# A change to a kernel

A Trainium2 kernel in Tile. Each change is traced through the code before it is run; then its result is given, and at the end why.

## The inputs

From the reference program:

~~~python
D_MODEL = 1024
BATCH = 1
SEQ = 512
DEPTH = 1
GRID_W = 64
CTX_LEN = 256
N_HEADS = 4
D_KEY = D_MODEL // 2
D_VAL = D_MODEL
HEAD_K = D_KEY // N_HEADS
HEAD_V = D_VAL // N_HEADS
DECAY_RANK = 16
DECAY_TAU = 16.0
CHUNK = 64
D_CONV = D_MODEL
CONV_W = 3
D_FF = ((-(-8 * D_MODEL // 3)) + 255) // 256 * 256
EPS = 1e-6
IN_SPLITS = (D_KEY, D_KEY, D_VAL, D_VAL, 2 * DECAY_RANK, D_CONV, D_CONV, D_CONV, D_MODEL, D_MODEL)
N_IN = sum(IN_SPLITS)
kernel_name = "hybrid_gla_shortconv_dit_block"
_drawn_inputs = setup_inputs
def setup_inputs(seed: int = 0) -> dict:
    key = jax.random.key(seed)
    ks = jax.random.split(key, 20)
    nrm = lambda k, shape, s: jax.random.normal(k, shape, jnp.float32) * s
    return {
        "x": nrm(ks[0], (BATCH, SEQ, D_MODEL), 1.0),
        "c": nrm(ks[1], (BATCH, D_MODEL), 1.0),
        "ctx": nrm(ks[2], (BATCH, CTX_LEN, D_MODEL), 1.0),
        "c_ctx": nrm(ks[3], (D_MODEL,), 1.0),
        "w_ada": nrm(ks[4], (DEPTH, D_MODEL, 6 * D_MODEL), 0.5 * D_MODEL ** -0.5),
        "b_ada": nrm(ks[5], (DEPTH, 6 * D_MODEL), 0.01),
        "g_mix": 1.0 + nrm(ks[6], (DEPTH, D_MODEL), 0.02),
        "w_in": nrm(ks[7], (DEPTH, D_MODEL, N_IN), D_MODEL ** -0.5),
        "w_dec_up": nrm(ks[8], (DEPTH, 2, DECAY_RANK, D_KEY), DECAY_RANK ** -0.5),
        "b_dec": nrm(ks[9], (DEPTH, 2, D_KEY), 0.1),
        "g_head": 1.0 + nrm(ks[10], (DEPTH, HEAD_V), 0.02),
        "w_gla_out": nrm(ks[11], (DEPTH, D_VAL, D_MODEL), D_VAL ** -0.5),
        "w_conv": nrm(ks[12], (DEPTH, CONV_W, D_CONV), CONV_W ** -0.5),
        "w_conv_out": nrm(ks[13], (DEPTH, D_CONV, D_MODEL), D_CONV ** -0.5),
        "w_mix_out": nrm(ks[14], (DEPTH, D_MODEL, D_MODEL), D_MODEL ** -0.5),
        "g_ffn": 1.0 + nrm(ks[15], (DEPTH, D_MODEL), 0.02),
        "w_ffn_in": nrm(ks[16], (DEPTH, D_MODEL, 2 * D_FF), D_MODEL ** -0.5),
        "w_ffn_out": nrm(ks[17], (DEPTH, D_FF, D_MODEL), D_FF ** -0.5),
        "g_final": 1.0 + nrm(ks[18], (D_MODEL,), 0.02),
    }
def setup_inputs(seed=0):
    import zlib
    import numpy as np
    out = dict(_drawn_inputs(seed))
    spreads = {}
    factors = {'ctx': 14.554,
     'c_ctx': 22.611,
     'b_ada': 4.45,
     'g_mix': 6.622,
     'w_dec_up': 3.214,
     'b_dec': 64.0,
     'g_head': 176.717,
     'g_ffn': 64.0,
     'g_final': 23.818}
    for name, (base, spread) in spreads.items():
        noise = np.random.default_rng([zlib.crc32(name.encode()), seed]).standard_normal(out[name].shape)
        drawn = base * np.exp(spread * noise) if base else spread * noise
        out[name] = __import__('jax').numpy.asarray(drawn.astype(out[name].dtype))
    for name, factor in factors.items():
        out[name] = (out[name] * factor).astype(out[name].dtype)
    return out
~~~

## The kernel

This version passes the check below. Parts that the changes do not touch are left out, as marked.

~~~python
from contextlib import ExitStack
import concourse.bass as bass
import concourse.tile as tile
from concourse import mybir
from concourse._compat import with_exitstack
from concourse.masks import make_identity
F32 = mybir.dt.float32
F32R = mybir.dt.float32r
BF16 = mybir.dt.bfloat16
U8 = mybir.dt.uint8
AF = mybir.ActivationFunctionType
ALU = mybir.AluOpType
PSUM = bass.MemoryType.PSUM
P = 128
D = 1024
KT = D // P
T = 512
TC = 256
NT = T // P
NC_ = TC // P
H = 4
HV = 256
CH = 64
DFF = 2816
FT = DFF // P
EPS = 1e-6
INV_TAU = 1.0 / 16.0
# ... lines 28 to 34 stand in the diff
                 w_ffn_in, w_ffn_out, g_final, out):
    nc = tc.nc
    x, ctxt, out = x[0], ctxt[0], out[0]
    w_ada, w_in, w_gla_out, w_conv_out, w_mix_out = (w[0] for w in (w_ada, w_in, w_gla_out, w_conv_out, w_mix_out))
    w_ffn_in, w_ffn_out = w_ffn_in[0], w_ffn_out[0]
    cst = ctx.enter_context(tc.tile_pool(name="cst", bufs=1))
    wp = ctx.enter_context(tc.tile_pool(name="wp", bufs=3))
# ... lines 42 to 49 stand in the diff
        return ep.tile(list(shape), dt, tag="ux", name=name, bufs=NX)
    def bank(name, shape=(P, 512)):
        return ps.tile(list(shape), F32, tag="ps", name=name, bufs=3)
    def gbank(name, shape=(P, 512)):
        return ps.tile(list(shape), F32, tag="pg", name=name, bufs=5)
    def f32(ap):
        return ap.bitcast(F32)
    def split(src, hi, lo):
        nc.scalar.copy(hi, src)
        nc.vector.tensor_sub(lo, src, f32(hi))
    def raw_unit(src, name):
        a, b = src.shape[0] // P, src.shape[1]
        r = wp.tile([P, a, b], F32, tag="raw", name=f"r_{name}", bufs=4)
        nc.sync.dma_start(r, src.rearrange("(a p) b -> p a b", p=P))
        return r
    def split_raw(r, name):
        shp = list(r.shape)
        hi = wp.tile(shp, F32R, tag="whi", name=f"h_{name}", bufs=4)
        lo = wp.tile(shp, F32R, tag="wlo", name=f"l_{name}", bufs=4)
        split(r, hi, lo)
        return hi, lo
    class Slab:
        def __init__(self, w, c0, n, name, k0=0, k1=KT):
            per = 1024 // n
            self.u = []
            for k in range(k0, k1, per):
                e = min(k + per, k1)
                hl = split_raw(raw_unit(w[k * P:e * P, c0:c0 + n], f"{name}_{k}"), f"{name}_{k}")
                self.u += [(hl, i) for i in range(e - k)]
            self.k0 = k0
        def at(self, k, cs):
            (hi, lo), i = self.u[k - self.k0]
            return hi[:, i, cs], lo[:, i, cs]
    def mm3(o, a, b, start, stop):
# ... lines 84 to 95 stand in the diff
    zeros = cst.tile([P, T], BF16, name="zeros")
    nc.vector.memset(zeros, 0.0)
    masks = []
    for d in range(2):
        m = u2(f"m{d}")
        s = 1 if d == 0 else -1
        nc.gpsimd.memset(m, 1.0)
        nc.gpsimd.affine_select(out=m[:, :P], in_=m[:, :P], compare_op=ALU.is_ge, fill=0.0, base=0,
                                pattern=[[s, P]], channel_multiplier=-s)
        mk = cst.tile([P, NT, P], U8, name=f"mask{d}")
# ... lines 106 to 182 stand in the diff
        for k in range(KT):
            mm3(o[:, lo:lo + n], slab.at(k, slice(j * P, (j + 1) * P)),
                (rhs[k][0][:, lo:lo + n], rhs[k][1][:, lo:lo + n]), k == 0, k == KT - 1)
        return o
    wdu = cst.tile([P, 512], F32R, name="wdu")
    wraw = u2("wraw")
    whi_ = u2("wdhi", F32R)
    for d in range(2):
        for r in range(4):
            nc.sync.dma_start(wraw[d * 64 + r * 16:d * 64 + r * 16 + 16, :], w_dec_up[0, d])
    nc.vector.tensor_copy(whi_, wraw)
    for d in range(2):
        a = d * 64
        nc.vector.tensor_copy(wdu[a:a + 32, :], f32(whi_)[a:a + 32, :])
        nc.vector.tensor_sub(wdu[a + 32:a + 64, :], wraw[a + 32:a + 64, :], f32(whi_)[a + 32:a + 64, :])
    ddT = cst.tile([P, TC + T], F32R, name="ddT")
    gp = tc.alloc_tile_pool(name="gp", bufs=1)
    og = []
    def g3(name, bufs, dt=F32, tag="g3"):
        return gp.tile([P, TC + T], dt, tag=tag, name=name, bufs=bufs)
    TP = []
    for d in range(2):
        t = gp.tile([P, NT, P], F32, name=f"TP{d}")
        nc.vector.memset(t, 0.0)
        TP.append(t)
    for hd in range(H):
        n = HV + 32 if hd == 0 else HV
        units = []
        per = 1024 // n
        for k in range(0, KT, per):
            e = min(k + per, KT)
            r = wp.tile([P, e - k, n], F32, tag="raw", name=f"r_v{hd}_{k}", bufs=4)
            nc.sync.dma_start(r[:, :, :HV], w_in[k * P:e * P, CV + hd * HV:CV + (hd + 1) * HV].rearrange("(a p) b -> p a b", p=P))
            if hd == 0:
                nc.sync.dma_start(r[:, :, HV:], w_in[k * P:e * P, CD:CD + 32].rearrange("(a p) b -> p a b", p=P))
            hi, lo = split_raw(r, f"v{hd}_{k}")
            units += [(hi[:, i, :], lo[:, i, :]) for i in range(e - k)]
        v = []
        for i in range(NC_ + NT):
            o = bank(f"v{hd}_{i}")
            for k in range(KT):
                a = hc[k] if i < NC_ else h[k]
                j = (i if i < NC_ else i - NC_) * P
                a = (a[0][:, j:j + P], a[1][:, j:j + P])
                mm3(o[:, :n], a, units[k], k == 0, k == KT - 1)
            t = gp.tile([P, HV], F32, tag="v", name=f"v{hd}_{i}", bufs=12)
            nc.scalar.copy(t, o[:, :HV])
            v.append(t)
            if hd == 0:
                st = gp.tile([P, 2, 2, 2, 16], F32, tag="st", name=f"st{i}", bufs=2)
                ddr = o[:, HV:HV + 32].rearrange("p (d r) -> p d r", d=2)
                ddh = gp.tile([P, 2, 16], F32R, tag="ddh", name=f"ddh{i}", bufs=2)
                nc.vector.tensor_copy(ddh, ddr)
                for m in range(2):
                    nc.vector.tensor_copy(st[:, :, m, 0, :], f32(ddh))
                    nc.vector.tensor_sub(st[:, :, m, 1, :], ddr, f32(ddh))
                tp = bank(f"ddt{i}")
                nc.tensor.transpose(tp[:, :P], st.rearrange("p a b c d -> p (a b c d)"), ident)
                nc.vector.tensor_copy(ddT[:, i * P:(i + 1) * P], tp[:, :P])
        r = []
        for q in range(2):
            t = wp.tile([P, 4, 256], F32, tag="raw", name=f"r_kq{hd}_{q}", bufs=4)
            nc.sync.dma_start(t[:, :, 0:P], w_in[q * 512:(q + 1) * 512, CK + hd * P:CK + (hd + 1) * P].rearrange("(a p) b -> p a b", p=P))
            nc.sync.dma_start(t[:, :, P:], w_in[q * 512:(q + 1) * 512, CQ + hd * P:CQ + (hd + 1) * P].rearrange("(a p) b -> p a b", p=P))
            r.append(split_raw(t, f"kq{hd}_{q}"))
        kq = Slab.__new__(Slab)
        kq.u, kq.k0 = [(r[k // 4], k % 4) for k in range(KT)], 0
        kT = g3(f"kT{hd}", 2, tag="kT")
        o = proj(kq, 0, f"kc{hd}", rhs=hc, n=TC)
        nc.scalar.copy(kT[:, :TC], o[:, :TC])
        o = proj(kq, 0, f"kl{hd}")
        nc.scalar.copy(kT[:, TC:], o)
        o = proj(kq, 1, f"q{hd}")
        qT = gp.tile([P, T], F32, tag="qT", name=f"qT{hd}", bufs=2)
        nc.vector.tensor_scalar_mul(qT, o, QSCALE)
        oacc = []
        for i in range(2):
            oacc.append(gbank(f"o{hd}{i}", (P, 2, HV)))
            nc.tensor.matmul(oacc[i].rearrange("p s c -> p (s c)"), zeros[:, :P], zeros, start=True, stop=False)
        t1s, las = [], []
        for d in range(2):
            bd = vec[:, R_BD + d * H + hd:R_BD + d * H + hd + 1]
            nbd = nbdec[:, d * H + hd:d * H + hd + 1]
            t1, la = g3(f"t1_{hd}{d}", 4), g3(f"la_{hd}{d}", 4)
            for (o0, n_) in ((0, TC), (TC, T)):
                z = gbank(f"z{hd}{d}{o0}")
                nc.tensor.matmul(z[:, :n_], wdu[d * 64:(d + 1) * 64, hd * P:(hd + 1) * P], ddT[d * 64:(d + 1) * 64, o0:o0 + n_],
                                 start=True, stop=True)
                nc.scalar.activation(t1[:, o0:o0 + n_], z[:, :n_], AF.Abs, bias=bd)
                nc.scalar.activation(la[:, o0:o0 + n_], z[:, :n_], AF.Relu, bias=nbd, scale=-1.0)
            nc.scalar.activation(t1, t1, AF.Exp, scale=-1.0)
            t1s.append(t1)
            las.append(la)
        for d in range(2):
            nc.scalar.activation(t1s[d], t1s[d], AF.Ln, bias=1.0)
            nc.vector.tensor_add(las[d], las[d], t1s[d])
        for d in range(2):
            la = las[d]
            b = g3(f"b_{hd}{d}", 4)
            if d == 0:
                nc.vector.tensor_tensor_scan(b, smask, la, 0.0, ALU.mult, ALU.add)
                mid, last = CH // 2 - 1, CH - 1
                first_half, second_half = 0, 1
            else:
                nc.vector.tensor_tensor_scan(b[:, ::-1], smask, la[:, ::-1], 0.0, ALU.mult, ALU.add)
# ... lines 288 to 290 left out
            NCH = (TC + T) // CH
            NLC = T // CH
            lat = bc[:, TC // CH:, :]
            X1 = gp.tile([P, NLC, CH], F32, tag="g2", name=f"X1_{hd}{d}", bufs=6)
            nc.vector.tensor_tensor(X1, lat, lat[:, :, mid:mid + 1].broadcast_to([P, NLC, CH]), ALU.subtract)
            k2 = g3(f"k2_{hd}{d}", 4)
            k2c = k2.rearrange("p (n c) -> p n c", c=CH)
            nc.vector.tensor_tensor(k2c, bc, bc[:, :, last:last + 1].broadcast_to([P, NCH, CH]), ALU.subtract)
            q1 = gp.tile([P, T], F32, tag="g2", name=f"q1_{hd}{d}", bufs=6)
            k1 = gp.tile([P, T], F32, tag="g2", name=f"k1_{hd}{d}", bufs=6)
            q2 = gp.tile([P, T], F32, tag="g2", name=f"q2_{hd}{d}", bufs=6)
            X1f = X1.rearrange("p n c -> p (n c)")
            nc.scalar.activation(q1, X1f, AF.Exp, scale=-INV_TAU)
            nc.scalar.activation(k1, X1f, AF.Exp, scale=INV_TAU)
            nc.scalar.activation(q2, b[:, TC:], AF.Exp, scale=-INV_TAU)
            nc.scalar.activation(k2, k2, AF.Exp, scale=INV_TAU)
            ed = sm.tile([P, NCH], F32, tag="ed", name=f"ed{hd}{d}")
            nc.scalar.activation(ed, bc[:, :, last], AF.Exp, scale=-INV_TAU)
            nc.vector.tensor_mul(q1, q1, qT)
            nc.vector.tensor_mul(k1, k1, kT[:, TC:])
            nc.vector.tensor_mul(q2, q2, qT)
            nc.vector.tensor_mul(k2, k2, kT)
            F = gbank(f"F{hd}{d}", (P, NT, P))
            nc.tensor.matmul(F.rearrange("p s c -> p (s c)"), zeros[:, :P], zeros, start=True, stop=True)
            HC = CH // 2
            for s_ in range(NT):
                for c_ in range(2):
                    for hf in range(2):
                        ko = c_ * CH + hf * HC
                        q0, q1_ = (c_ * CH, (c_ + 1) * CH) if hf == first_half else (ko, ko + HC)
                        nc.tensor.matmul(F[ko:ko + HC, s_, q0:q1_], k1[:, s_ * P + ko:s_ * P + ko + HC],
                                         q1[:, s_ * P + q0:s_ * P + q1_], start=True, stop=True)
                ko, qo = first_half * CH, second_half * CH
                nc.tensor.matmul(F[ko:ko + CH, s_, qo:qo + CH], k2[:, TC + s_ * P + ko:TC + s_ * P + ko + CH],
                                 q2[:, s_ * P + qo:s_ * P + qo + CH], start=True, stop=True)
            nc.vector.copy_predicated(TP[d], masks[d], F)
            ed2 = ed.rearrange("p (s a) -> p s a", a=2)
            NS = NCH // 2
            q2p = q2.rearrange("p (s a c) -> p s a c", a=2, c=CH)
            k2p = k2.rearrange("p (s a c) -> p s a c", a=2, c=CH)
            nc.vector.tensor_tensor(q2p[:, :, second_half, :], q2p[:, :, second_half, :],
                                    ed2[:, NC_:, first_half:first_half + 1].broadcast_to([P, NT, CH]), ALU.mult)
            nc.vector.tensor_tensor(k2p[:, :, first_half, :], k2p[:, :, first_half, :],
                                    ed2[:, :, second_half:second_half + 1].broadcast_to([P, NS, CH]), ALU.mult)
            dec = sm.tile([P, NS], F32, tag="dec", name=f"dec{hd}{d}")
            nc.vector.tensor_tensor(dec, ed2[:, :, 0], ed2[:, :, 1], ALU.mult)
            order = list(range(NS)) if d == 0 else [1, 0] + list(range(NS - 1, NC_ - 1, -1))
            S = None
            for idx, s_ in enumerate(order):
                if s_ >= NC_:
                    i = s_ - NC_
                    nc.tensor.matmul(oacc[i // 2][:, i % 2, :], q2[:, i * P:(i + 1) * P], S, start=False, stop=False)
                if idx == NS - 1:
                    break
                tp = gbank(f"kt{hd}{d}{s_}")
                nc.tensor.transpose(tp[:, :P], k2[:, s_ * P:(s_ + 1) * P], ident)
                kt = gp.tile([P, P], F32, tag="kt", name=f"kt{hd}{d}{s_}", bufs=4)
                nc.scalar.copy(kt, tp[:, :P])
                kv = gbank(f"kv{hd}{d}{s_}")
                nc.tensor.matmul(kv[:, :HV], kt, v[s_], start=True, stop=True)
                Sn = gp.tile([P, HV], F32, tag="S", name=f"S{hd}{d}{s_}", bufs=4)
                if S is None:
                    nc.vector.tensor_copy(Sn, kv[:, :HV])
                else:
                    nc.vector.scalar_tensor_tensor(Sn, S, dec[:, s_:s_ + 1], kv[:, :HV], ALU.mult, ALU.add)
                S = Sn
        pf = gp.tile([P, T], F32, tag="g2", name=f"pf{hd}", bufs=6)
        nc.vector.tensor_add(pf, TP[0].rearrange("p s c -> p (s c)"), TP[1].rearrange("p s c -> p (s c)"))
        ss = sm.tile([P, NT], F32, tag="sso", name=f"sso{hd}")
        ops = []
        for s_ in range(NT):
            o = oacc[s_ // 2][:, s_ % 2, :]
            sl = slice(s_ * P, (s_ + 1) * P)
            nc.tensor.matmul(o, pf[:, sl], v[NC_ + s_], start=False, stop=s_ % 2 == 1)
            ops.append(o)
        for s_ in range(NT):
            junk = gp.tile([P, HV], F32, tag="junk", name=f"ju{hd}{s_}")
            nc.scalar.activation(junk, ops[s_], AF.Square, accum_out=ss[:, s_:s_ + 1])
        r = rstd_of(ss, NT, HV, f"o{hd}")
        ot = [gbank(f"ot{hd}{j}") for j in range(2)]
        for s_ in range(NT):
            on = gp.tile([P, HV], F32, tag="on", name=f"on{hd}{s_}", bufs=2)
            nc.scalar.mul(on, ops[s_], r[:, s_:s_ + 1])
            for j in range(2):
                nc.tensor.transpose(ot[j][:, s_ * P:(s_ + 1) * P], on[:, j * P:(j + 1) * P], ident)
        for j in range(2):
            t = u2(f"og{hd}{j}")
            nc.vector.tensor_scalar_mul(t, ot[j], vec[:, R_GH + j:R_GH + j + 1])
            og.append(t)
    for hd in range(H):
        sl_ = Slab(w_in, CG + hd * HV, HV, f"g{hd}")
        for j in range(2):
            o = proj(sl_, j, f"g{hd}_{j}")
            t = u2(f"sg{hd}_{j}")
            nc.scalar.activation(t, o, AF.Silu)
            nc.vector.tensor_mul(og[2 * hd + j], og[2 * hd + j], t)
    mg = []
    for pr in range(KT // 2):
        sl_ = Slab(w_in, CGB + pr * 256, 256, f"gb{pr}")
        for j in range(2):
            o = proj(sl_, j, f"gb{pr}{j}")
            t = u2(f"m{pr}{j}")
            nc.scalar.activation(t, o, AF.Sigmoid)
# ... lines 394 to 432 stand in the diff
            o = proj(sl_, j, f"cc{pr}{j}")
# ... lines 434 to 440 stand in the diff
            ct = 2 * pr + j
            o = proj(sl_, j, f"ch{pr}{j}")
            t = ux(f"u{ct}", F32, (P, ROWS, GW))
            nc.vector.tensor_mul(t, o.rearrange("p (r w) -> p r w", w=GW), ccs[j].rearrange("p (r w) -> p r w", w=GW))
            uc = ux(f"uc{ct}", F32, (P, ROWS, GW))
            w_ = [vec[:, R_WC + i * KT + ct:R_WC + i * KT + ct + 1] for i in range(3)]
            nc.vector.tensor_scalar_mul(uc, t, w_[1])
# ... lines 448 to 454 stand in the diff
            t = ux(f"cbu{pr}{j}")
            nc.vector.tensor_mul(t, o, ucs[j].rearrange("p r w -> p (r w)"))
            hi, lo = ux(f"cuh{pr}{j}", F32R), ux(f"cul{pr}{j}", F32R)
# ... lines 458 to 463 stand in the diff
            nc.vector.tensor_mul(mg[2 * pr + j], o, mg[2 * pr + j])
    oghl = []
    for i, t in enumerate(og):
        hi, lo = ux(f"ogh{i}", F32R), ux(f"ogl{i}", F32R)
        split(t, hi, lo)
# ... lines 469 to 474 stand in the diff
            o = proj(sl_, j, f"ga{pr}{j}")
            t = ux(f"sa{pr}{j}")
            nc.scalar.activation(t, o, AF.Sigmoid)
            sa.append(t)
        sl_ = Slab(w_gla_out, pr * 256, 256, f"go{pr}")
        for j in range(2):
            i = 2 * pr + j
            o = proj(sl_, j, f"yg{pr}{j}", rhs=oghl)
            t = ux(f"yg{pr}{j}")
            nc.vector.tensor_mul(t, o, sa[j])
            nc.vector.tensor_add(t, t, mg[i])
# ... lines 486 to 497 stand in the diff
    for t in range(NT):
        xt = [u2(f"x1_{t}{i}") for i in range(2)]
        for i in range(2):
            nc.sync.dma_start(xt[i], x[t * P:(t + 1) * P, i * 512:(i + 1) * 512])
# ... lines 502 to 576 stand in the diff
def kernel(**inputs):
    import numpy as _np
    import concourse.bacc as _bacc
    import concourse.tile as _tile
    from concourse import mybir as _mybir
    from concourse.bass_utils import run_bass_kernel_spmd as _run
    nc = _bacc.Bacc("TRN2", target_bir_lowering=False, num_devices=1, dynamic_dma_scratch_size=1024)
    arrays, args = {}, []
    for name in _INS:
        a = _np.ascontiguousarray(inputs[name])
        arrays[f"in_{name}_dram"] = a
        args.append(nc.dram_tensor(f"in_{name}_dram", a.shape, _mybir.dt.from_np(a.dtype), kind="ExternalInput").ap())
    for i, (shape, dtype) in enumerate(_OUTS):
        dt = _mybir.dt.from_np(_np.dtype(dtype))
        args.append(nc.dram_tensor(f"out_{i}_dram", shape, dt, kind="ExternalOutput").ap())
    with _tile.TileContext(nc) as tc:
        hybrid_block(tc, *args)
    r = _run(nc, [arrays], core_ids=[0])
    return r.results[0]["out_0_dram"]
~~~

## The check

Each version is built for the chip and then run in the instruction-level simulator with its race detector on. The run must end, and the outputs must be finite and agree with the reference within bounds. A version can fail by a data race, a semaphore race, a deadlock, NaN or inf, wrong values, a read of memory that it has not written, or a refusal by the build. The simulator fills memory that was never written with NaN and refuses most reads of bytes that still belong to an earlier tile. Tile gives a tile its slot at its first write; tiles of one tag take their slots in the order in which the code first writes them, while other ready work may be reordered; a deadlock over slots is found when the kernel is built.

## Change 1, to the kernel above

~~~diff
--- before.py
+++ after.py
@@ -28,7 +28,7 @@
 QSCALE = 128.0 ** -0.5
 CQ, CK, CV, CG, CD = 0, 512, 1024, 2048, 3072
 CCB, CCC, CCH, CGA, CGB = 3104, 4128, 5152, 6176, 7200
-R_C, R_CC, R_GM, R_GF, R_BA, R_GH, R_BD, R_WC, R_N = 0, 8, 16, 24, 32, 80, 82, 90, 114
+R_GM, R_GF, R_BA, R_GH, R_BD, R_WC, R_N = 0, 8, 16, 64, 66, 74, 98
 @with_exitstack
 def hybrid_block(ctx: ExitStack, tc: tile.TileContext, x, c, ctxt, c_ctx, w_ada, b_ada, g_mix, w_in,
                  w_dec_up, b_dec, g_head, w_gla_out, w_conv, w_conv_out, w_mix_out, g_ffn,
@@ -42,8 +42,8 @@
     up = ctx.enter_context(tc.tile_pool(name="up", bufs=1))
     sm = ctx.enter_context(tc.tile_pool(name="sm", bufs=4))
     ps = ctx.enter_context(tc.tile_pool(name="ps", bufs=8, space=PSUM))
-    NU = 34
-    NX = 45
+    NU = 44
+    NX = 35
     def u2(name, dt=F32, shape=(P, 512)):
         return up.tile(list(shape), dt, tag="u2", name=name, bufs=NU)
     def ux(name, dt=F32, shape=(P, 512)):
@@ -84,12 +84,115 @@
         nc.tensor.matmul(o, a[0], b[0], start=start, stop=False)
         nc.tensor.matmul(o, a[0], b[1], start=False, stop=False)
         nc.tensor.matmul(o, a[1], b[0], start=False, stop=stop)
+    def rstd_of(ss, n, width, name):
+        r = sm.tile([P, n], F32, tag=f"rs{n}", name=f"rs_{name}")
+        nc.scalar.activation(r, ss, AF.Sqrt, bias=eps, scale=1.0 / width)
+        nc.vector.reciprocal(r, r)
+        return r
+    c_rows = cst.tile([16, P], F32, name="c_rows")
+    nc.sync.dma_start(c_rows[0:8, :], c.rearrange("o (r f) -> (o r) f", f=P))
+    nc.sync.dma_start(c_rows[8:16, :], c_ctx.rearrange("(r f) -> r f", f=P))
+    w_ada_v = w_ada[:, :2 * D].rearrange("(q a p) (s f) -> q p a s f", q=2, p=P, s=2)
+    def ada_load(f):
+        us = []
+        for q in range(2):
+            u = wp.tile([P, 4, 2, P], F32, tag="raw", name=f"r_wa{f}_{q}", bufs=4)
+            for s_ in range(2):
+                nc.sync.dma_start(u[:, :, s_, :], w_ada_v[q][:, :, s_, f * P:(f + 1) * P])
+            us.append(u)
+        return us
+    wa = {0: ada_load(0)}
     ident = cst.tile([P, P], F32, name="ident")
     make_identity(nc, ident)
+    eps = cst.tile([P, 1], F32, name="eps")
+    nc.vector.memset(eps, EPS)
     ones = cst.tile([P, P], F32, name="ones")
     nc.vector.memset(ones, 1.0)
-    eps = cst.tile([P, 1], F32, name="eps")
-    nc.vector.memset(eps, EPS)
+    cps = bank("cps")
+    nc.tensor.transpose(cps[:, :16], c_rows, ident[:16, :16])
+    c2 = cst.tile([P, 16], F32, name="c2")
+    nc.scalar.activation(c2, cps[:, :16], AF.Silu)
+    c2v = c2.rearrange("p (s k) -> p k s", s=2)
+    vrow = u2("vrow")
+    vec = cst.tile([P, R_N], F32, name="vec")
+    nbdec = cst.tile([P, 2 * H], F32, name="nbdec")
+    def small_vectors():
+        for r0, src in ((R_GM, g_mix), (R_GF, g_ffn), (R_BA, b_ada), (R_GH, g_head)):
+            n = src.shape[1] // P
+            nc.sync.dma_start(vrow[r0:r0 + n, :P], src.rearrange("o (r f) -> (o r) f", f=P))
+        nc.sync.dma_start(vrow[R_BD:R_BD + 8, :P], b_dec[0].rearrange("d (r f) -> (d r) f", f=P))
+        nc.sync.dma_start(vrow[R_WC:R_WC + 24, :P], w_conv[0].rearrange("d (r f) -> (d r) f", f=P))
+        vps = bank("vps")
+        nc.tensor.transpose(vps[:, :R_N], vrow[:R_N, :P], ident[:R_N, :R_N])
+        nc.vector.tensor_copy(vec, vps[:, :R_N])
+        nc.vector.tensor_scalar_mul(nbdec, vec[:, R_BD:R_BD + 2 * H], -1.0)
+    hp = tc.alloc_tile_pool(name="hp", bufs=1)
+    xsT = hp.tile([P, KT, T], F32, name="xsT")
+    xcT = hp.tile([P, KT, TC], F32, name="xcT")
+    def tokens(i):
+        src, dst, j = (x, xsT, i) if i < NT else (ctxt, xcT, i - NT)
+        xt = hp.tile([P, D], F32, tag="xt", name=f"xt{i}", bufs=4)
+        nc.sync.dma_start(xt, src[j * P:(j + 1) * P, :])
+        junk = hp.tile([P, D], F32, tag="jk", name=f"junk{i}", bufs=1)
+        ss = sm.tile([P, 1], F32, tag="ss", name=f"ss{i}")
+        nc.scalar.activation(junk, xt, AF.Square, accum_out=ss)
+        r = rstd_of(ss, 1, D, f"x{i}")
+        nc.vector.tensor_scalar_mul(xt, xt, r)
+        for hh_ in range(2):
+            tp = gbank(f"xtp{i}_{hh_}", (P, 4, P))
+            for k in range(4):
+                nc.tensor.transpose(tp[:, k, :], xt[:, (hh_ * 4 + k) * P:(hh_ * 4 + k + 1) * P], ident)
+            if hh_ == 0:
+                nc.scalar.copy(dst[:, :4, j * P:(j + 1) * P], tp)
+            else:
+                nc.vector.tensor_copy(dst[:, 4:, j * P:(j + 1) * P], tp)
+    modT = cst.tile([P, KT, 2, 2], F32, name="modT")
+    gs = cst.tile([P, KT, 2], F32, name="gs")
+    rows = {}
+    def ada_rows(f):
+        rows[f] = gbank(f"ada{f}")
+        for q in range(2):
+            for k in range(4):
+                nc.tensor.matmul(rows[f][0:2, :256], c2v[:, q * 4 + k, :], wa[f][q][:, k].rearrange("p s f -> p (s f)"),
+                                 start=(q + k == 0), stop=(q == 1 and k == 3))
+    h, hc = [], []
+    def modulate(f):
+        rsb = sm.tile([2, 256], F32, tag="adar", name=f"adar{f}", bufs=2)
+        nc.vector.tensor_copy(rsb, rows[f][0:2, :256])
+        cp = gbank(f"adac{f}")
+        for s_ in range(2):
+            nc.tensor.transpose(cp[:, 2 * s_:2 * s_ + 2], rsb[:, s_ * P:(s_ + 1) * P], ident[0:2, 0:2])
+        nc.vector.tensor_tensor(modT[:, f], cp[:, 0:4].rearrange("p (s c) -> p s c", s=2),
+                                vec[:, R_BA + f:R_BA + f + KT + 1:KT].unsqueeze(2).broadcast_to([P, 2, 2]), ALU.add)
+        nc.vector.scalar_tensor_tensor(gs[:, f, :], modT[:, f, 1, :], 1.0,
+                                       vec[:, R_GM + f:R_GM + f + 1].broadcast_to([P, 2]), ALU.add, ALU.mult)
+        for src, dst, j in ((xcT, hc, 1), (xsT, h, 0)):
+            if j:
+                t = u2(f"hc{f}", F32R, (P, 2, TC))
+                hi, lo = t[:, 0, :], t[:, 1, :]
+            else:
+                hi, lo = u2(f"hh{f}", F32R), u2(f"hl{f}", F32R)
+            g_, sh = gs[:, f, j:j + 1], modT[:, f, 0, j:j + 1]
+            nc.scalar.activation(hi, src[:, f, :], AF.Identity, scale=g_, bias=sh)
+            nc.vector.tensor_scalar(src[:, f, :], src[:, f, :], g_, sh, ALU.mult, ALU.add)
+            nc.vector.tensor_sub(lo, src[:, f, :], f32(hi))
+            dst.append((hi, lo))
+    tokens(0)
+    wa[1] = ada_load(1)
+    ada_rows(0)
+    for i in range(1, NT):
+        tokens(i)
+    ada_rows(1)
+    small_vectors()
+    for f in range(2, KT):
+        wa[f] = ada_load(f)
+        if f < 2 + NC_:
+            tokens(NT + f - 2)
+        ada_rows(f)
+        modulate(f - 2)
+    modulate(KT - 2)
+    modulate(KT - 1)
+    hp.release()
     smask = cst.tile([P, TC + T], BF16, name="smask")
     nc.vector.memset(smask, 1.0)
     nc.vector.memset(smask.rearrange("p (n c) -> p n c", c=CH)[:, :, 0:1], 0.0)
@@ -106,77 +209,6 @@
         for s_ in range(NT):
             nc.vector.tensor_copy(mk[:, s_, :], m[:, :P])
         masks.append(mk)
-    vrow = u2("vrow")
-    for r0, src in ((R_C, c), (R_CC, c_ctx.unsqueeze(0)), (R_GM, g_mix), (R_GF, g_ffn), (R_BA, b_ada), (R_GH, g_head)):
-        n = src.shape[1] // P
-        nc.sync.dma_start(vrow[r0:r0 + n, :P], src.rearrange("o (r f) -> (o r) f", f=P))
-    nc.sync.dma_start(vrow[R_BD:R_BD + 8, :P], b_dec[0].rearrange("d (r f) -> (d r) f", f=P))
-    nc.sync.dma_start(vrow[R_WC:R_WC + 24, :P], w_conv[0].rearrange("d (r f) -> (d r) f", f=P))
-    vps = bank("vps")
-    nc.tensor.transpose(vps[:, :R_N], vrow[:R_N, :P], ident[:R_N, :R_N])
-    vec = cst.tile([P, R_N], F32, name="vec")
-    nc.vector.tensor_copy(vec, vps[:, :R_N])
-    nbdec = cst.tile([P, 2 * H], F32, name="nbdec")
-    nc.vector.tensor_scalar_mul(nbdec, vec[:, R_BD:R_BD + 2 * H], -1.0)
-    c2 = cst.tile([P, 16], F32, name="c2")
-    nc.scalar.activation(c2, vec[:, R_C:R_C + 16], AF.Silu)
-    c2v = c2.rearrange("p (s k) -> p k s", s=2)
-    def rstd_of(ss, n, width, name):
-        r = sm.tile([P, n], F32, tag=f"rs{n}", name=f"rs_{name}")
-        nc.scalar.activation(r, ss, AF.Sqrt, bias=eps, scale=1.0 / width)
-        nc.vector.reciprocal(r, r)
-        return r
-    hp = tc.alloc_tile_pool(name="hp", bufs=1)
-    xsT = hp.tile([P, KT, T], F32, name="xsT")
-    xcT = hp.tile([P, KT, TC], F32, name="xcT")
-    for i in range(NT + NC_):
-        src, dst, j = (x, xsT, i) if i < NT else (ctxt, xcT, i - NT)
-        xt = raw_unit(src[j * P:(j + 1) * P, :], f"x{i}")[:, 0, :]
-        junk = wp.tile([P, D], F32, tag="whi", name=f"junk{i}", bufs=4)
-        ss = sm.tile([P, 1], F32, tag="ss", name=f"ss{i}")
-        nc.scalar.activation(junk, xt, AF.Square, accum_out=ss)
-        r = rstd_of(ss, 1, D, f"x{i}")
-        xs = wp.tile([P, D], F32, tag="wlo", name=f"xs{i}", bufs=4)
-        nc.vector.tensor_scalar_mul(xs, xt, r)
-        for hh_ in range(2):
-            tp = gbank(f"xtp{i}_{hh_}", (P, 4, P))
-            for k in range(4):
-                nc.tensor.transpose(tp[:, k, :], xs[:, (hh_ * 4 + k) * P:(hh_ * 4 + k + 1) * P], ident)
-            nc.any.tensor_copy(dst[:, hh_ * 4:hh_ * 4 + 4, j * P:(j + 1) * P], tp)
-    modT = cst.tile([P, 16, 2], F32, name="modT")
-    for s_ in range(8):
-        row = gbank(f"ada{s_}")
-        for q in range(2):
-            r = raw_unit(w_ada[q * 512:(q + 1) * 512, s_ * 256:(s_ + 1) * 256], f"wa{s_}_{q}")
-            for k in range(4):
-                nc.tensor.matmul(row[0:2, :256], c2v[:, q * 4 + k, :], r[:, k, :],
-                                 start=(q + k == 0), stop=(q == 1 and k == 3))
-        rsb = sm.tile([2, 256], F32, tag="adar", name=f"adar{s_}", bufs=2)
-        nc.vector.tensor_copy(rsb, row[0:2, :256])
-        cp = gbank(f"adac{s_}")
-        for k in range(2):
-            nc.tensor.transpose(cp[:, 2 * k:2 * k + 2], rsb[:, k * P:(k + 1) * P], ident[0:2, 0:2])
-        nc.vector.tensor_tensor(modT[:, 2 * s_:2 * s_ + 2, :], cp[:, 0:4].rearrange("p (f s) -> p f s", s=2),
-                                vec[:, R_BA + 2 * s_:R_BA + 2 * s_ + 2].unsqueeze(2).broadcast_to([P, 2, 2]), ALU.add)
-    gs = cst.tile([P, KT, 2], F32, name="gs")
-    nc.vector.scalar_tensor_tensor(gs, modT[:, KT:2 * KT, :], 1.0,
-                                   vec[:, R_GM:R_GM + KT].unsqueeze(2).broadcast_to([P, KT, 2]), ALU.add, ALU.mult)
-    h, hc = [], []
-    for k in range(KT):
-        tmp = u2(f"ht{k}")
-        nc.vector.tensor_scalar(tmp, xsT[:, k, :], gs[:, k, 0:1], modT[:, k, 0:1], ALU.mult, ALU.add)
-        hi, lo = u2(f"hh{k}", F32R), u2(f"hl{k}", F32R)
-        split(tmp, hi, lo)
-        h.append((hi, lo))
-        if k % 2 == 0:
-            tmp = u2(f"hct{k}", F32, (P, 2, TC))
-            hi, lo = u2(f"hch{k}", F32R, (P, 2, TC)), u2(f"hcl{k}", F32R, (P, 2, TC))
-            for m in range(2):
-                nc.vector.tensor_scalar(tmp[:, m, :], xcT[:, k + m, :], gs[:, k + m, 1:2], modT[:, k + m, 1:2],
-                                        ALU.mult, ALU.add)
-            split(tmp, hi, lo)
-            hc += [(hi[:, m, :], lo[:, m, :]) for m in range(2)]
-    hp.release()
     def proj(slab, j, name, rhs=None, lo=0, n=T, o=None):
         rhs = rhs or h
         o = bank(name) if o is None else o
@@ -394,39 +426,46 @@
             mg.append(t)
     gp.release()
     ep = ctx.enter_context(tc.tile_pool(name="ep", bufs=1))
-    gt1 = [ux(f"gt1{i}") for i in range(2)]
     mod2 = cst.tile([P, 16], F32, name="mod2")
-    for i in range(2):
-        nc.sync.dma_start(gt1[i], b_ada[0, 2 * D + i * 512:2 * D + (i + 1) * 512].partition_broadcast(P))
-    def ada_acc(s_):
-        acc = ux(f"acc{s_}", F32, (P, 256))
-        for q in range(2):
-            r = raw_unit(w_ada[q * 512:(q + 1) * 512, s_ * 256:(s_ + 1) * 256], f"wa{s_}_{q}")
+    gates = {}
+    ada_todo = [(2, q) for q in range(4)] + [(3, q) for q in range(4)] + [(4, q) for q in range(4)] + [(5, q) for q in range(4)]
+    ada_open = []
+    def ada_tick():
+        for m, q, acc in ada_open:
+            o = gbank(f"ad{m}{q}")
+            if m in (2, 5):
+                nc.tensor.matmul(o[:, :256], ones, acc, start=True, stop=True)
+                g_ = gates[m][q // 2][:, (q % 2) * 256:(q % 2 + 1) * 256]
+                nc.vector.tensor_add(g_, g_, o[:, :256])
+            else:
+                for j in range(2):
+                    nc.tensor.matmul(o[:, 2 * j:2 * j + 2], acc[:, j * P:(j + 1) * P], ones[:, 0:2], start=True, stop=True)
+                c_ = (m - 3) * KT + 2 * q
+                nc.vector.tensor_tensor(mod2[:, c_:c_ + 2], o[:, 0:4].rearrange("p (f s) -> p f s", s=2)[:, :, 0],
+                                        vec[:, R_BA + 24 + c_:R_BA + 24 + c_ + 2], ALU.add)
+        ada_open.clear()
+        if not ada_todo:
+            return
+        m, q = ada_todo.pop(0)
+        if m in (2, 5) and q == 0:
+            gates[m] = [u2(f"gt{m}{i}") for i in range(2)]
+            for i in range(2):
+                nc.sync.dma_start(gates[m][i], b_ada[0, m * D + i * 512:m * D + (i + 1) * 512].partition_broadcast(P))
+        acc = u2(f"acc{m}{q}", F32, (P, 256))
+        for z in range(2):
+            c0 = m * D + q * 256
+            w_ = raw_unit(w_ada[z * 512:(z + 1) * 512, c0:c0 + 256], f"wa{m}{q}_{z}")
             for k in range(4):
-                ck = c2[:, q * 4 + k:q * 4 + k + 1]
-                if q + k == 0:
-                    nc.vector.tensor_scalar_mul(acc, r[:, k, :], ck)
+                ck = c2[:, z * 4 + k:z * 4 + k + 1]
+                if z + k == 0:
+                    nc.vector.tensor_scalar_mul(acc, w_[:, k, :], ck)
                 else:
-                    nc.vector.scalar_tensor_tensor(acc, r[:, k, :], ck, acc, ALU.mult, ALU.add)
-        return acc
-    def ada_gate(gt, m, q):
-        acc = ada_acc(m * 4 + q)
-        o = gbank(f"gt{m}{q}")
-        nc.tensor.matmul(o[:, :256], ones, acc, start=True, stop=True)
-        g_ = gt[q // 2][:, (q % 2) * 256:(q % 2 + 1) * 256]
-        nc.vector.tensor_add(g_, g_, o[:, :256])
-    def ada_mod(q):
-        acc = ada_acc(12 + q)
-        o = gbank(f"md{q}")
-        for j in range(2):
-            nc.tensor.matmul(o[:, 2 * j:2 * j + 2], acc[:, j * P:(j + 1) * P], ones[:, 0:2], start=True, stop=True)
-        nc.vector.tensor_tensor(mod2[:, 2 * q:2 * q + 2], o[:, 0:4].rearrange("p (f s) -> p f s", s=2)[:, :, 0],
-                                vec[:, R_BA + 24 + 2 * q:R_BA + 24 + 2 * q + 2], ALU.add)
-    ada_steps = [lambda q=q: ada_gate(gt1, 2, q) for q in range(4)] + [lambda q=q: ada_mod(q) for q in range(8)]
+                    nc.vector.scalar_tensor_tensor(acc, w_[:, k, :], ck, acc, ALU.mult, ALU.add)
+        ada_open.append((m, q, acc))
     ROWS, GW = T // CH, 64
     cu = []
     for pr in range(KT // 2):
-        ada_steps.pop(0)()
+        ada_tick()
         sl_ = Slab(w_in, CCC + pr * 256, 256, f"cc{pr}")
         ccs = []
         for j in range(2):
@@ -434,7 +473,7 @@
             t = ux(f"cc{pr}{j}")
             nc.scalar.copy(t, o)
             ccs.append(t)
-        ada_steps.pop(0)()
+        ada_tick()
         sl_ = Slab(w_in, CCH + pr * 256, 256, f"ch{pr}")
         ucs = []
         for j in range(2):
@@ -448,7 +487,7 @@
             nc.vector.scalar_tensor_tensor(uc[:, :, 1:], t[:, :, :GW - 1], w_[0], uc[:, :, 1:], ALU.mult, ALU.add)
             nc.vector.scalar_tensor_tensor(uc[:, :, :GW - 1], t[:, :, 1:], w_[2], uc[:, :, :GW - 1], ALU.mult, ALU.add)
             ucs.append(uc)
-        ada_steps.pop(0)()
+        ada_tick()
         sl_ = Slab(w_in, CCB + pr * 256, 256, f"cb{pr}")
         for j in range(2):
             o = proj(sl_, j, f"cb{pr}{j}")
@@ -458,6 +497,7 @@
             split(t, hi, lo)
             cu.append((hi, lo))
     for pr in range(KT // 2):
+        ada_tick()
         sl_ = Slab(w_conv_out, pr * 256, 256, f"co{pr}")
         for j in range(2):
             o = proj(sl_, j, f"yc{pr}{j}", rhs=cu)
@@ -469,6 +509,7 @@
         oghl.append((hi, lo))
     me = []
     for pr in range(KT // 2):
+        ada_tick()
         sl_ = Slab(w_in, CGA + pr * 256, 256, f"ga{pr}")
         sa = []
         for j in range(2):
@@ -486,12 +527,6 @@
             hi, lo = ux(f"meh{i}", F32R), ux(f"mel{i}", F32R)
             split(t, hi, lo)
             me.append((hi, lo))
-    gt2 = [u2(f"gt2{i}") for i in range(2)]
-    for i in range(2):
-        nc.sync.dma_start(gt2[i], b_ada[0, 5 * D + i * 512:5 * D + (i + 1) * 512].partition_broadcast(P))
-    ada_steps += [lambda q=q: ada_gate(gt2, 5, q) for q in range(4)]
-    for st_ in ada_steps:
-        st_()
     gs2 = cst.tile([P, KT], F32, name="gs2")
     nc.vector.scalar_tensor_tensor(gs2, mod2[:, KT:], 1.0, vec[:, R_GF:R_GF + KT], ALU.add, ALU.mult)
     x1 = []
@@ -502,75 +537,79 @@
         x1.append(xt)
     sso = cst.tile([P, NT, 2], F32, name="ssm")
     h2 = [(u2(f"h2h{k}", F32R), u2(f"h2l{k}", F32R)) for k in range(KT)]
+    def norm2(t):
+        ss = sm.tile([P, 1], F32, tag="ss", name=f"s2_{t}")
+        nc.vector.tensor_add(ss, sso[:, t, 0:1], sso[:, t, 1:2])
+        r = rstd_of(ss, 1, D, f"f{t}")
+        dg = sm.tile([P, P], F32, tag="dg", name=f"dg{t}", bufs=2)
+        nc.vector.tensor_scalar_mul(dg, ident, r)
+        for q in range(2):
+            tp = gbank(f"x1t{t}{q}", (P, 4, P))
+            for k in range(4):
+                nc.tensor.matmul(tp[:, k, :], x1[t][q][:, k * P:(k + 1) * P], dg, start=True, stop=True)
+            tmp = u2(f"h2t{t}{q}", F32, (P, 4, P))
+            for k in range(4):
+                kk = 4 * q + k
+                g_, sh = gs2[:, kk:kk + 1], mod2[:, kk:kk + 1]
+                hi, lo = (a[:, t * P:(t + 1) * P] for a in h2[kk])
+                nc.scalar.activation(hi, tp[:, k, :], AF.Identity, scale=g_, bias=sh)
+                nc.vector.tensor_scalar(tmp[:, k, :], tp[:, k, :], g_, sh, ALU.mult, ALU.add)
+                nc.vector.tensor_sub(lo, tmp[:, k, :], f32(hi))
     for ch in range(2):
         sl_ = Slab(w_mix_out, ch * 512, 512, f"mx{ch}")
         for t in range(NT):
-            o = gbank(f"mx{ch}{t}")
+            o = bank(f"mx{ch}{t}")
             for k in range(KT):
                 mm3(o, tuple(a[:, t * P:(t + 1) * P] for a in me[k]), sl_.at(k, slice(0, 512)), k == 0, k == KT - 1)
             tmp = u2(f"mt{ch}{t}")
-            nc.vector.tensor_mul(tmp, o, gt1[ch])
+            nc.vector.tensor_mul(tmp, o, gates[2][ch])
             nc.vector.tensor_add(x1[t][ch], x1[t][ch], tmp)
             nc.scalar.activation(tmp, x1[t][ch], AF.Square, accum_out=sso[:, t, ch:ch + 1])
-    for t in range(NT):
-        ss = sm.tile([P, 1], F32, tag="ss", name=f"s2_{t}")
-        nc.vector.tensor_add(ss, sso[:, t, 0:1], sso[:, t, 1:2])
-        r = rstd_of(ss, 1, D, f"f{t}")
-        for q in range(2):
-            xs = u2(f"xs2_{t}{q}")
-            nc.vector.tensor_scalar_mul(xs, x1[t][q], r)
-            tp = gbank(f"x1t{t}{q}", (P, 4, P))
-            for k in range(4):
-                kk = 4 * q + k
-                nc.tensor.transpose(tp[:, k, :], xs[:, k * P:(k + 1) * P], ident)
-            tmp = u2(f"h2t{t}{q}", F32, (P, 4, P))
-            for k in range(4):
-                kk = 4 * q + k
-                nc.vector.tensor_scalar(tmp[:, k, :], tp[:, k, :], gs2[:, kk:kk + 1], mod2[:, kk:kk + 1], ALU.mult, ALU.add)
-                split(tmp[:, k, :], h2[kk][0][:, t * P:(t + 1) * P], h2[kk][1][:, t * P:(t + 1) * P])
+            if ch == 1:
+                norm2(t)
     act = []
     for pr in range(FT // 2):
-        sa_ = Slab(w_ffn_in, pr * 256, 256, f"fa{pr}")
-        sil = []
-        for j in range(2):
-            o = bank(f"fa{pr}{j}")
-            if pr == 0:
-                proj(sa_, j, "", rhs=h2, lo=0, n=256, o=o)
-                proj(sa_, j, "", rhs=h2, lo=256, n=256, o=o)
-            else:
-                proj(sa_, j, "", rhs=h2, o=o)
-            t = u2(f"sil{pr}{j}")
-            nc.scalar.activation(t, o, AF.Silu)
-            sil.append(t)
-        sb_ = Slab(w_ffn_in, DFF + pr * 256, 256, f"fb{pr}")
-        for j in range(2):
-            o = proj(sb_, j, f"fb{pr}{j}", rhs=h2)
-            nc.vector.tensor_mul(sil[j], sil[j], o)
-            hi, lo = ux(f"ah{pr}{j}", F32R), ux(f"al{pr}{j}", F32R)
-            split(sil[j], hi, lo)
+        fa = Slab(w_ffn_in, pr * 256, 256, f"fa{pr}")
+        fb = Slab(w_ffn_in, DFF + pr * 256, 256, f"fb{pr}")
+        todo = [(fa, 0), (fa, 1), (fb, 0), (fb, 1)]
+        if pr == 0:
+            obs = [gbank(f"f{pr}{i}") for i in range(4)]
+            for c0 in (0, 256):
+                for (sl_, j), o in zip(todo, obs):
+                    proj(sl_, j, "", rhs=h2, lo=c0, n=256, o=o)
+        else:
+            obs = [proj(sl_, j, f"f{pr}{i}", rhs=h2) for i, (sl_, j) in enumerate(todo)]
+        for j in range(2):
+            sil = u2(f"sil{pr}{j}")
+            nc.scalar.activation(sil, obs[j], AF.Silu)
+            nc.vector.tensor_mul(sil, sil, obs[2 + j])
+            mk = ux if len(act) < 15 else u2
+            hi, lo = mk(f"ah{pr}{j}", F32R), mk(f"al{pr}{j}", F32R)
+            split(sil, hi, lo)
             act.append((hi, lo))
     gfb = [u2(f"gfb{i}") for i in range(2)]
     for i in range(2):
         nc.sync.dma_start(gfb[i], g_final[i * 512:(i + 1) * 512].partition_broadcast(P))
     sso = cst.tile([P, NT, 2], F32, name="ssf")
+    KL = 16
     for ch in range(2):
         sl_ = Slab(w_ffn_out, ch * 512, 512, f"fo{ch}", 0, FT)
         obs = [(gbank if (t + ch) % 2 else bank)(f"fo{ch}{t}") for t in range(NT)]
-        for k in range(FT):
-            for t in range(NT):
-                mm3(obs[t], tuple(a[:, t * P:(t + 1) * P] for a in act[k]), sl_.at(k, slice(0, 512)), k == 0, k == FT - 1)
+        steps = [(k, t) for k in range(KL) for t in range(NT)] + [(k, t) for t in range(NT) for k in range(KL, FT)]
+        for k, t in steps:
+            mm3(obs[t], tuple(a[:, t * P:(t + 1) * P] for a in act[k]), sl_.at(k, slice(0, 512)), k == 0, k == FT - 1)
         for t in range(NT):
             tmp = u2(f"ft{ch}{t}")
-            nc.vector.tensor_mul(tmp, obs[t], gt2[ch])
+            nc.vector.tensor_mul(tmp, obs[t], gates[5][ch])
             nc.vector.tensor_add(x1[t][ch], x1[t][ch], tmp)
             nc.scalar.activation(tmp, x1[t][ch], AF.Square, accum_out=sso[:, t, ch:ch + 1])
-    for t in range(NT):
-        ss = sm.tile([P, 1], F32, tag="ss", name=f"sf{t}")
-        nc.vector.tensor_add(ss, sso[:, t, 0:1], sso[:, t, 1:2])
-        r = rstd_of(ss, 1, D, f"fin{t}")
-        for i in range(2):
-            nc.vector.scalar_tensor_tensor(x1[t][i], x1[t][i], r, gfb[i], ALU.mult, ALU.mult)
-            nc.sync.dma_start(out[t * P:(t + 1) * P, i * 512:(i + 1) * 512], x1[t][i])
+            if ch == 1:
+                ss = sm.tile([P, 1], F32, tag="ss", name=f"sf{t}")
+                nc.vector.tensor_add(ss, sso[:, t, 0:1], sso[:, t, 1:2])
+                r = rstd_of(ss, 1, D, f"fin{t}")
+                for i in range(2):
+                    nc.vector.scalar_tensor_tensor(x1[t][i], x1[t][i], r, gfb[i], ALU.mult, ALU.mult)
+                    nc.sync.dma_start(out[t * P:(t + 1) * P, i * 512:(i + 1) * 512], x1[t][i])
 _INS = ["x", "c", "ctx", "c_ctx", "w_ada", "b_ada", "g_mix", "w_in", "w_dec_up", "b_dec", "g_head", "w_gla_out",
         "w_conv", "w_conv_out", "w_mix_out", "g_ffn", "w_ffn_in", "w_ffn_out", "g_final"]
 _OUTS = [((1, 512, 1024), "float32")]
~~~

### Trace

1. Hunks in order.
   - R_ constants drop R_C/R_CC, giving R_N = 98.
   - NU goes 34 to 44 and NX 45 to 35.
   - A new front part adds `c_rows`, `ada_load` (tag raw), `tokens` (xt, jk, pg), `ada_rows`, `modulate` and `small_vectors`; the old block goes.
   - `ada_tick` replaces `ada_steps`, with gates and acc in u2.
   - Ticks are placed before twelve conv slabs, four `co` and four `ga`.
   - `norm2` uses a diagonal matmul and the mix banks move to `ps`.
   - The FFN holds four banks per `pr`, and `act` is split over ux and u2.
   - The `fo` loop is split at KL = 16 and the final norm is folded in.

2. Space, since the ep phase was already near the limit.
   - wp is 12 × 4096 = 49152, up is 44 × 2048 = 90112, ep is 35 × 2048 = 71680; together 210944.
   - cst: c_rows, ident and ones 1536; eps 32; c2 64; vec 416 padded; nbdec 32; modT 128; gs 64; smask 1536; zeros 1024; masks 1024; wdu 2048; ddT 3072; mod2 64; gs2, ssm and ssf 96. Sum 11136.
   - sm: ss, rs1, rs4, sso and dec 640; ed 256; adar 2048; dg 1024. Sum 3968.
   - The total is 226048. The Trainium skill's SBUF page gives 224 KiB active = 229376; the kernel sets a scratch of 1024, leaving about 228,200. It fits by about 2,100 bytes.
   - The gp phase has about 60 KiB instead of ep's 70. hp holds 16+8+16+4 = 44 KiB. Both are smaller.

3. Is every row of `vrow[:98]` written? g_mix fills 0..8, g_ffn 8..16, b_ada (48 rows) 16..64, g_head 64..66, b_dec 66..74, w_conv 74..98. No gap. `c_rows` gets rows 0..8 and 8..16, and `cps` turns them into [128,16], so `c2` keeps its layout s*8+k. `ident` and `eps` are written before `cps` and the first `tokens(0)`.

4. Ada indices. `w_ada_v` maps row q*512+a*128+p and column s*1024+f. `ada_rows(f)` pairs `c2v[:, q*4+k, :]` with `wa[f][q][:, k]`, so columns 0..127 are shift and 128..255 scale for block f. The `cp` column is 2*s+c. The bias slice `R_BA+f : R_BA+f+KT+1 : KT` yields two items, f and f+8. For f=7 they are 23 and 31, matching b_ada rows 7 and 15. `gs` uses modT index s=1, the scale.

5. Can the early slots lock? Raw has 4: wa0 and wa1 fill it, and wa2's first write waits for `ada_rows(0)`, already issued in code order. For pg (5): rows0 and rows1 live, token banks evacuated in pairs, ada2 makes three, then adac0. At f=3 rows1 and rows2 live, plus two token banks at most, then ada3. Never above five. jk with one buffer only serialises the Square writes.

6. In-place work. `tensor_scalar_mul(xt, xt, r)` follows the Square that reads xt, and r depends on that Square. In `modulate`, `hi` reads `src`, then VectorE overwrites `src`, then `lo = src - hi`. The cross-engine write-after-read is tracked by tile history. hi+lo reproduces the VectorE value even where ScalarE's fused rounding differs. `hc` packs hi and lo in one [P,2,256] tile, and proj slices 0..256 or 128-wide parts of each.

7. u2 occupancy. vrow leaves, then 24 h/hc tiles stay. og adds 8, making 32. hc is last read in head 3, so mg takes the count to 32 again after 8 leave. Two pairs of gates make 36, and two accs plus a temporary stay under 44. Later x1 8 + h2 16 + gates 4 = 28 plus temporaries.

8. FFN storage. `len(act) < 15` puts 15 pairs = 30 tiles in ux of 35, and 7 pairs = 14 in u2. At pr=10: x1 8 + gates[5] 2 + h2 16 + 14 = 40, with up to two sil, 42 of 44. ux in the merge: oghl 16, me 12, sa7, yg6, meh6, mel6 = 32. For i=7 oghl's last reader has run before yg7 is written. No overflow.

9. Ticks number 12+4+4 = 20; 16 items are popped and the seventeenth tick, first in the `ga` loop, closes (5,3). mod2 column c_ is 0..7 for m=3 and 8..15 for m=4, with bias rows 24+c_. `gs2` comes after all ticks, and gates[2] is complete by the fifth.

10. The FFN from pr=1 takes four `bank` tiles while `ps` has bufs=3. Does the fourth projection wait on itself? Its slot comes from obs[0], whose only reader is `activation(sil, obs[0], AF.Silu)`. That instruction needs obs[0] and the next u2 slot, nothing of obs[3]; sil0 is also the first u2 write of this trip. It may run ahead while TensorE waits. obs[3] then takes obs[0]'s slot; obs[1] is freed by its Silu and obs[2] by the first multiply, so pr=2 proceeds. No cycle. For pr=0 four gbanks fit in five; the second half's start clears only bits, as the PSUM page says, and the first half's sums are finished data.

11. Weight slots, whi/wlo 4. fa and fb are two units each: exactly 4. `fo` has 11 units of two k. Up to k=15 all t finish each k, releasing in turn. The tail keeps k 16..21, units 8, 9, 10, live across t: three of four. For pr=0 both column passes use the same four units.

12. `fo` banks: each ch uses two of each tag, and ch=1's second `bank` reuses a ch=0 one after its multiply. `norm2`: x1.T @ diag(r) gives x1[tok,f]*r[tok]. The four starts in one bank touch disjoint columns and never accumulate. It runs at ch==1 after both sso columns are written, and `sso` is rebound only later. The two-engine reads of `tp` share a bank; Tile orders same-bank pairs.

13. Weighing: nothing found fails. The riskiest new access is the fourth `ps` bank against bufs=3. It closes by `nc.scalar.activation(sil, obs[j], AF.Silu)`, which depends only on obs[0] and an available u2 slot. Next is the space margin of about 2,100 bytes. The forecast is a pass.

Verdict before the run: it passes the check (chance of passing: 84 in 100).

### Result

The version read memory that it had not written, or went out of bounds.

~~~text
RuntimeError: Attempt to read data for sbuf tensor xcT_99 (id: 17) accessed memory that's partially uninitialized
~~~

## Trying a fix

The message names `xcT`, whose memory is read while part of it is unwritten; 99 and 17 only label the tensor. In the changed front part the loop at f=2 runs `tokens(NT + f - 2)`, that is `tokens(4)`, which fills columns 0..127 of `xcT`. It then calls `modulate(0)`, whose `nc.scalar.activation(hi, src[:, f, :], ...)` reads all 256 columns of `xcT[:, 0, :]`. Columns 128..255 come from `tokens(5)`, called only at f=3. Tile orders a read after writes that the code has already issued, not later ones. The line `if f < 2 + NC_:` sets this off. A repair can issue both context tiles before the first `modulate`. Doing so at f=2 keeps the interleaved front, while delaying `modulate` would hold more `pg` banks. `xsT` is complete before the loop.

~~~diff
--- before.py
+++ after.py
@@ -187,6 +187,7 @@
     for f in range(2, KT):
         wa[f] = ada_load(f)
-        if f < 2 + NC_:
-            tokens(NT + f - 2)
+        if f == 2:
+            for i in range(NC_):
+                tokens(NT + i)
         ada_rows(f)
         modulate(f - 2)
~~~

Both halves of `xcT` are now written before `modulate(0)`, and `tokens(5)` no longer follows it. No space is added. During the two calls `rows[0]` and `rows[1]` hold two of five `pg` banks, leaving three for the copied-out token banks; then `ada_rows(2)` and `adac0` fit. The `xt` tag still has four buffers in turn. The remaining risk is a fault that this early stop hid, in the gates, the four-bank FFN or `norm2`; their indices and starts recount cleanly. Chance of passing: 90 in 100.

The patched version passed the check.

The pass confirms that `xcT` was the only fault the check meets; the patched version was not run on a chip. The patch cures it: both context blocks are written before `modulate(0)`. It gives up one piece of the interleaving, `tokens(5)` after `modulate(0)`, and keeps the rest of the change. Calling both `tokens` before the `f` loop should also mend it, but that version was not run.

## Why change 1 failed

The deciding rule comes from the check: a version can fail by a read of memory that it has not written, and the `nc.scalar.activation` in `modulate(0)` made such a read. Before the change, `for i in range(NT + NC_)` ended before anything read `xcT`. A chip would be harmed too (not run): `hc[0]` would take whatever SBUF held for context tokens 128..255, and `tokens(5)` would later put unmodulated values into block 0, whose `hc` pair is already built.

The trace in hindsight. No step asked who writes `xcT` before `modulate(0)`. Step 3 made that check for `vrow`, `c_rows`, `ident` and `eps`, but not for `xcT`. Step 5 followed the early trips, but only to count banks and slots. Step 6 described the packed `hc` tile, "proj slices 0..256 or 128-wide parts of each", and looked at the write-after-read between ScalarE and VectorE. It took the 256 source columns as filled.

Writing out the calls with NT=4 and NC_=2 would have shown it: `tokens(4)`, `modulate(0)`, `tokens(5)`, `modulate(1)`.

Step 13 instead ranked the fourth `ps` bank and the space margin as the riskiest places. The patched version keeps both and passes.

To carry over. When a producer loop and a consumer are interleaved, list the calls in issue order with real indices, and compare the slice each producer writes with the full slice the first consumer reads. Here the producer fills token columns across all feature blocks, while the consumer takes one feature block across all token columns.
